# A change to a kernel

A Trainium2 kernel in Tile. Each change is traced through the code before it is run; then its result is given, and at the end why.

## The inputs

From the reference program:

~~~python
D_MODEL = 2048
BATCH = 1
SEQ = 512
DEPTH = 1
HEAD_DIM = 64
D_MIX = D_MODEL
SWA_HEADS = D_MIX // (2 * HEAD_DIM)
SWA_KV_HEADS = SWA_HEADS // 4
SB_HEADS = D_MIX // (2 * HEAD_DIM)
GQA_GROUP = SWA_HEADS // SWA_KV_HEADS
WINDOW = 128
BLOCK = 128
N_BUCKETS = 32
MAX_DISTANCE = 128
D_FF = 4 * D_MODEL
EPS = 1e-6
SWA_Q_W = SWA_HEADS * HEAD_DIM
SWA_KV_W = SWA_KV_HEADS * HEAD_DIM
SB_W = SB_HEADS * HEAD_DIM
D_IN = SWA_Q_W + 2 * SWA_KV_W + 3 * SB_W
D_CAT = SWA_Q_W + SB_W
kernel_name = "hymba_swa_sink_stickbreaking_sqrelu"
_drawn_inputs = setup_inputs
def setup_inputs(seed: int = 0) -> dict:
    key = jax.random.key(seed)
    ks = jax.random.split(key, 13)
    f32 = jnp.float32
    x = jax.random.normal(ks[0], (BATCH, SEQ, D_MODEL), f32)
    norm_attn_g = 1.0 + 0.02 * jax.random.normal(ks[1], (DEPTH, D_MODEL), f32)
    w_in = jax.random.normal(ks[2], (DEPTH, D_MODEL, D_IN), f32) * D_MODEL ** -0.5
    q_norm_g = 1.0 + 0.02 * jax.random.normal(ks[3], (DEPTH, HEAD_DIM), f32)
    k_norm_g = 1.0 + 0.02 * jax.random.normal(ks[4], (DEPTH, HEAD_DIM), f32)
    sinks = 0.5 * jax.random.normal(ks[5], (DEPTH, SWA_HEADS), f32)
    rel_bias = 0.5 * jax.random.normal(ks[6], (N_BUCKETS, SWA_HEADS), f32)
    swa_out_g = 1.0 + 0.02 * jax.random.normal(ks[7], (DEPTH, SWA_Q_W), f32)
    sb_out_g = 1.0 + 0.02 * jax.random.normal(ks[8], (DEPTH, SB_W), f32)
    w_out = jax.random.normal(ks[9], (DEPTH, D_CAT, D_MODEL), f32) * D_CAT ** -0.5
    norm_mlp_g = 1.0 + 0.02 * jax.random.normal(ks[10], (DEPTH, D_MODEL), f32)
    w_up = jax.random.normal(ks[11], (DEPTH, D_MODEL, D_FF), f32) * D_MODEL ** -0.5
    w_down = jax.random.normal(ks[12], (DEPTH, D_FF, D_MODEL), f32) * D_FF ** -0.5
    return {"x": x, "norm_attn_g": norm_attn_g, "w_in": w_in, "q_norm_g": q_norm_g,
            "k_norm_g": k_norm_g, "sinks": sinks, "rel_bias": rel_bias,
            "swa_out_g": swa_out_g, "sb_out_g": sb_out_g, "w_out": w_out,
            "norm_mlp_g": norm_mlp_g, "w_up": w_up, "w_down": w_down}
def setup_inputs(seed=0):
    import zlib
    import numpy as np
    out = dict(_drawn_inputs(seed))
    spreads = {}
    factors = {'q_norm_g': 4.68,
     'k_norm_g': 5.938,
     'sinks': 31.144,
     'swa_out_g': 76.833,
     'sb_out_g': 80.678,
     'norm_mlp_g': 14.3}
    for name, (base, spread) in spreads.items():
        noise = np.random.default_rng([zlib.crc32(name.encode()), seed]).standard_normal(out[name].shape)
        drawn = base * np.exp(spread * noise) if base else spread * noise
        out[name] = __import__('jax').numpy.asarray(drawn.astype(out[name].dtype))
    for name, factor in factors.items():
        out[name] = (out[name] * factor).astype(out[name].dtype)
    return out
~~~

## The kernel

This version passes the check below. Parts that the changes do not touch are left out, as marked.

~~~python
import math
from collections import deque
from contextlib import ExitStack
from functools import partial
import numpy as np
import concourse.bass as bass
import concourse.tile as tile
from concourse import mybir
from concourse._compat import with_exitstack
F32 = mybir.dt.float32
F32R = mybir.dt.float32r
AF = mybir.ActivationFunctionType
ALU = mybir.AluOpType
AX = mybir.AxisListType
PSUM = bass.MemoryType.PSUM
DRAM = bass.MemoryType.DRAM
P = 128
T = 512
NT = T // P
D = 2048
KD = D // P
DFF = 8192
# ... lines 23 to 27 left out
EPS = 1e-6
# ... lines 29 to 32 left out
LN_SCALE = 2.0 ** -44
# ... lines 34 to 37 left out
    large = max_exact + (np.log(ratio) / math.log(128 / max_exact) * (NB - max_exact)).astype(np.int32)
    bucket = np.where(d < max_exact, d, np.minimum(large, NB - 1))
    e = np.zeros((NB + 1, RV), np.float32)
    for i in range(RV):
        dist = 255 - i
        if 0 <= dist < P:
            e[bucket[dist], i] = 1.0
        else:
            e[NB, i] = NEG
    return e
@with_exitstack
def hymba_layer(ctx: ExitStack, tc: tile.TileContext, x, norm_attn_g, w_in, q_norm_g, k_norm_g,
                sinks, rel_bias, swa_out_g, sb_out_g, w_out, norm_mlp_g, w_up, w_down, sel, eye, out):
    nc = tc.nc
    x, out = x[0], out[0]
    w_in, w_out, w_up, w_down = w_in[0], w_out[0], w_up[0], w_down[0]
    nc.scalar.preload_act_table_set("natural_log_exp_and_others")
# ... lines 55 to 70 stand in the diff
        nc.scalar.copy(out=hi, in_=st)
        nc.vector.tensor_tensor(out=lo, in0=st, in1=hi.bitcast(F32), op=ALU.subtract)
    def wchunk(load, name, perm=None):
        st = wst.tile([P, 2, 512], F32, tag="st", name=f"st_{name}")
        load(st)
        hi = whl.tile([P, 2, 512], F32R, tag="hi", name=f"hi_{name}")
        lo = whl.tile([P, 2, 512], F32R, tag="lo", name=f"lo_{name}")
        if perm is None:
            split(st, hi, lo)
        else:
            src, dst = perm
            for kk in range(2):
                s, h, l = src(st[:, kk]), dst(hi[:, kk]), dst(lo[:, kk])
                nc.scalar.copy(out=h, in_=s)
                nc.vector.tensor_tensor(out=l, in0=s, in1=h.bitcast(F32), op=ALU.subtract)
        return hi, lo
    def cols(w, c0):
        v = w.rearrange("(k p) c -> p k c", p=P)
        return lambda c: (lambda st: nc.sync.dma_start(out=st, in_=v[:, 2 * c:2 * c + 2, c0:c0 + 512]))
    def mm3(ps, a, b, first, last):
        (ah, al), (bh, bl) = a, b
        nc.tensor.matmul(ps, ah, bh, start=first, stop=False)
        nc.tensor.matmul(ps, ah, bl, start=False, stop=False)
        nc.tensor.matmul(ps, al, bh, start=False, stop=last)
    ident = const.tile([P, P], F32, name="ident")
    nc.scalar.dma_start(out=ident, in_=eye)
    NG = 50
    gT = const.tile([P, NG], F32, name="gT")
    gin = wk.tile([16, P], F32, tag="wb", name="gin")
    nc.scalar.dma_start(out=gin, in_=norm_attn_g.rearrange("o (k p) -> (o k) p", p=P))
    xv = x.rearrange("(t p) c -> p t c", p=P)
    ss1 = const.tile([P, NT, 4], F32, name="ss1")
    hT = []
    kv_src = cols(w_in, O1)
    def xblock(n):
        xb = wtp.tile([P, NT, 512], F32, tag="wt", name=f"xb{n}")
        if n == 0:
            nc.sync.dma_start(out=xb[:, :, 0:256], in_=xv[:, :, 0:256])
            kv_parts.append(wchunk(kv_src(0), "kv0"))
            nc.sync.dma_start(out=xb[:, :, 256:512], in_=xv[:, :, 256:512])
        else:
            nc.sync.dma_start(out=xb, in_=xv[:, :, n * 512:(n + 1) * 512])
        return xb
    def xpose(n, xb):
        for kk in range(4):
            k = 4 * n + kk
# ... lines 117 to 123 stand in the diff
            hT.append(h)
    def xsquares(n, xb):
        for t in range(NT):
            junk = wk.tile([P, 512], F32, tag="wd", name=f"jx{n}_{t}")
            nc.scalar.activation(out=junk, in_=xb[:, t], func=AF.Square, accum_out=ss1[:, t, n:n + 1])
    kv_parts = []
    gps = bank("gps")
    nc.tensor.transpose(gps[:, 0:16], gin, ident[0:16, 0:16])
    nc.vector.tensor_copy(out=gT[:, 0:16], in_=gps[:, 0:16])
    xbs = [xblock(0)]
    ps_kv = [pp.tile([P, 512], F32, tag="pp", name=f"ps_kv{m}") for m in range(4)]
    def kv_products(n, parts):
        for cc, (hi, lo) in enumerate(parts):
            for m in range(4):
                ms = slice(m * P, (m + 1) * P)
                for kk in range(2):
                    k = 4 * n + 2 * cc + kk
                    mm3(ps_kv[m], (hi[:, kk, ms], lo[:, kk, ms]), (hT[k][:, 0], hT[k][:, 1]), k == 0, k == KD - 1)
    for n in range(4):
        if n:
            kv_parts = [wchunk(kv_src(2 * n), f"kv{2 * n}")]
        if n + 1 < 4:
            xbs.append(xblock(n + 1))
        kv_parts.append(wchunk(kv_src(2 * n + 1), f"kv{2 * n + 1}"))
# ... lines 148 to 151 left out
    graw = wk.tile([NG, P], F32, tag="wa", name="graw")
# ... lines 153 to 159 left out
    gps2 = bank("gps2")
    nc.tensor.transpose(gps2[:, 0:NG], graw, ident[0:NG, 0:NG])
    nc.vector.tensor_copy(out=gT[:, 16:NG], in_=gps2[:, 16:NG])
    nc.vector.tensor_scalar(out=gT[:, 48:49], in0=gT[:, 48:49], scalar1=0.125, scalar2=None, op0=ALU.mult)
    lnb = const.tile([P, 1], F32, name="lnb")
    nc.vector.memset(lnb, 0.5 * math.log(LN_SCALE))
    epsb = const.tile([P, 1], F32, name="epsb")
    nc.vector.memset(epsb, EPS * LN_SCALE)
    c15 = const.tile([P, 1], F32, name="c15")
    nc.vector.memset(c15, 1.5)
    ones2 = const.tile([P, 2], F32, name="ones2")
    nc.vector.memset(ones2, 1.0)
    bo32 = wk.tile([P, P], F32, tag="wb", name="bo32")
# ... lines 173 to 175 left out
    bo = const.tile([P, P], F32R, name="bo")
    nc.vector.tensor_copy(out=bo, in_=bo32)
    def rsqrt(ms, y, t1):
        nc.scalar.activation(out=y, in_=ms, func=AF.Ln, scale=LN_SCALE)
        nc.scalar.activation(out=y, in_=y, func=AF.Exp, scale=-0.5, bias=lnb)
        nc.scalar.square(out=t1, in_=y)
        nc.vector.tensor_tensor(out=t1, in0=ms, in1=t1, op=ALU.mult)
        nc.vector.tensor_scalar(out=t1, in0=t1, scalar1=-0.5, scalar2=1.5, op0=ALU.mult, op1=ALU.add)
        nc.vector.tensor_tensor(out=y, in0=y, in1=t1, op=ALU.mult)
    def rnorm(sums, n, r, name):
        ms = sm.tile([P, NT], F32, tag="ms", name=f"ms_{name}")
        t1 = sm.tile([P, NT], F32, tag="t1", name=f"t1_{name}")
        nc.vector.tensor_scalar(out=ms, in0=sums, scalar1=1.0 / n, scalar2=EPS, op0=ALU.mult, op1=ALU.add)
        rsqrt(ms, r, t1)
    def spread(r, dst, name):
        ps = bank(f"sp_{name}")
        for t in range(NT):
            nc.tensor.transpose(ps[:, t * P:(t + 1) * P], r[:, t:t + 1].broadcast_to([P, P]), ident)
        nc.vector.tensor_copy(out=dst, in_=ps)
    r1 = const.tile([P, NT], F32, name="r1")
# ... lines 196 to 202 stand in the diff
    nc.scalar.dma_start(out=sel_sb, in_=sel)
    rb = const.tile([NB + 1, NH], F32, name="rb")
    nc.vector.memset(rb, 1.0)
    nc.scalar.dma_start(out=rb[0:NB], in_=rel_bias)
    sink = const.tile([P, NH], F32, name="sink")
    nc.scalar.dma_start(out=sink, in_=sinks.broadcast_to([P, NH]))
    bps = bank("bps")
    nc.tensor.matmul(bps[0:NH, 0:RV], rb, sel_sb, start=True, stop=True)
    rv = wk.tile([NH, RV], F32, tag="we", name="rv")
    nc.vector.tensor_copy(out=rv, in_=bps[0:NH, 0:RV])
    skew = dram.tile([NH, P, RV], F32, name="skew")
    nc.scalar.dma_start(out=skew, in_=rv.rearrange("h (o i) -> h o i", o=1).broadcast_to([NH, P, RV]))
    def bias_ap(h):
        a = skew[h]
        return bass.AP(tensor=a.tensor, offset=a.offset + P - 1, ap=[[RV - 1, P], [1, 2 * P]])
    chains, units, flight, clock = [], deque(), deque(), [0]
    def enqueue(pair_units):
        for u in pair_units:
            units.append((clock[0] + LAG, u))
    def pump():
        clock[0] += 1
        chains[:] = [g for g in chains if next(g, None) is not None]
        if clock[0] % 2:
            begun = bool(units) and units[0][0] <= clock[0]
            if begun:
                begin, end = units.popleft()[1]
                begin()
                flight.append(end)
            flight.append(None) if not begun and flight else None
        elif len(flight) > 1:
            end = flight.popleft()
            if flight[0] is None:
                flight.clear()
            end()
# ... lines 237 to 239 left out
    def group_T(src, name, evac, perm=None, after=None):
        ps = [pp.tile([P, 512], F32, tag="pp", name=f"ps_{name}{m}") for m in range(4)]
        for c in range(KD // 2):
            hi, lo = wchunk(src(c), f"{name}{c}", perm)
            for m in range(4):
                ms = slice(m * P, (m + 1) * P)
                for kk in range(2):
                    k = 2 * c + kk
                    mm3(ps[m], (hi[:, kk, ms], lo[:, kk, ms]), (hT[k][:, 0], hT[k][:, 1]),
                        k == 0, k == KD - 1)
# ... lines 250 to 253 left out
        return [evac(m, ps[m]) for m in range(4)]
    def hilo(src, o):
        nc.scalar.copy(out=o[:, 0], in_=src)
        nc.gpsimd.tensor_tensor(out=o[:, 1], in0=src, in1=o[:, 0].bitcast(F32), op=ALU.subtract)
    def evacuated(ps, by, name):
        f = wk.tile([P, T], F32, tag="nf", bufs=4, name=f"f_{name}")
        nc.vector.scalar_tensor_tensor(out=f, in0=ps, scalar=by, in1=rbc, op0=ALU.mult, op1=ALU.mult)
        return f
    def normed(ps, gcol, name):
        qf = evacuated(ps, 1.0, name)
        o = qkp.tile([P, 2, T], F32R, tag="qk", name=f"hl_{name}")
        def chain():
            sq = wk.tile([P, T], F32, tag="wb", name=f"sq_{name}")
            nc.scalar.square(out=sq, in_=qf)
            sh = wk.tile([P, T], F32R, tag="wc", name=f"sh_{name}")
            nc.scalar.copy(out=sh, in_=sq)
            sl = wk.tile([P, T], F32R, tag="wd", name=f"sl_{name}")
            nc.vector.tensor_tensor(out=sl, in0=sq, in1=sh.bitcast(F32), op=ALU.subtract)
            for _ in range(CHAIN):
                yield True
            mp = bank(f"mp_{name}")
            nc.tensor.matmul(mp, bo, sh, start=True, stop=False)
            nc.tensor.matmul(mp, bo, sl, start=False, stop=True)
            y = wk.tile([P, T], F32, tag="wc", name=f"y_{name}")
            t1 = wk.tile([P, T], F32, tag="wd", name=f"qt_{name}")
            nc.scalar.activation(out=y, in_=mp, func=AF.Ln, scale=LN_SCALE, bias=epsb)
            nc.scalar.activation(out=y, in_=y, func=AF.Exp, scale=-0.5, bias=lnb)
            nc.scalar.square(out=t1, in_=y)
            nc.vector.scalar_tensor_tensor(out=t1, in0=mp, scalar=EPS, in1=t1, op0=ALU.add, op1=ALU.mult)
            nc.scalar.activation(out=t1, in_=t1, func=AF.Identity, scale=-0.5, bias=c15)
            nc.vector.scalar_tensor_tensor(out=qf, in0=qf, scalar=gT[:, gcol:gcol + 1], in1=y,
                                           op0=ALU.mult, op1=ALU.mult)
            nc.vector.tensor_tensor(out=qf, in0=qf, in1=t1, op=ALU.mult)
            hilo(qf, o)
        g = chain()
        next(g)
        chains.append(g)
        return o
    def scaled(ps, by, name):
        f = evacuated(ps, by, name)
        o = qkp.tile([P, 2, T], F32R, tag="qk", name=f"hl_{name}")
# ... lines 295 to 301 stand in the diff
        else:
            sq = wk.tile([P, T], F32, tag="we", name=f"osq{branch}_{c}")
            nc.scalar.square(out=sq, in_=av)
            nc.gpsimd.tensor_tensor(out=S[branch], in0=S[branch], in1=sq, op=ALU.add)
        if keep:
            return parts(av, branch, c)
        o = wk.tile([P, T], F32, tag="we", name=f"o{branch}_{c}")
        nc.scalar.copy(out=o, in_=av)
        nc.sync.dma_start(out=oscr[8 * branch + c], in_=o)
# ... lines 311 to 317 stand in the diff
        return o
    def fetch(branch, c):
        f = wk.tile([P, T], F32, tag="we", name=f"of{branch}_{c}")
        nc.sync.dma_start(out=f, in_=oscr[8 * branch + c])
        return parts(f, branch, c)
    def kv_evac(m, ps):
        if m < 2:
            return normed(ps, 49, f"k{m}")
        return evacuated(ps, 1.0, f"v{m}")
    kT0, kT1, vf0, vf1 = [kv_evac(m, ps_kv[m]) for m in range(4)]
    kT = [kT0, kT1]
    va = [vp.tile([P, KVW], F32, tag="v", name=f"va{t}") for t in range(NT)]
    def va_turn():
        yield True
        for t in range(NT):
            tr = bank(f"vt{t}")
            for m, f in enumerate((vf0, vf1)):
                nc.tensor.transpose(tr[:, m * P:(m + 1) * P], f[:, t * P:(t + 1) * P], ident)
            nc.vector.tensor_copy(out=va[t], in_=tr[:, 0:KVW])
    chains.append(va_turn())
    def swa_pair(g, m, q, turned):
# ... lines 339 to 341 left out
        bias = []
        def load_bias():
            bias.append(wk.tile([P, 2, 2 * P], F32, tag="bias", name=f"bias{c}"))
            for s in range(2):
                nc.sync.dma_start(out=bias[0][:, s], in_=bias_ap(heads[s]))
        prs_of = {}
        def scores(hf):
            sc = [bank(f"sc{c}_{hf}{s}") for s in range(2)]
            for nn in range(2):
# ... lines 351 to 353 left out
                for a, b in ((0, 0), (0, 1), (1, 0)):
                    for s in range(2):
                        rows = slice(s * DH, (s + 1) * DH)
# ... lines 357 to 360 left out
        def softmax(hf, sc):
            prs = []
            bt = bias[0]
            for s in range(2):
                h = heads[s]
                pr = wk.tile([P, 2, 256], F32, tag=("wa", "wb")[s], name=f"pr{c}_{hf}{s}")
                scv = sc[s].rearrange("p (n k) -> p n k", n=2)
                if hf == 0:
                    nc.gpsimd.memset(pr[:, 0, 0:P], NEG)
                    nc.vector.tensor_tensor(out=pr[:, 0, P:], in0=scv[:, 0, P:], in1=bt[:, s, P:], op=ALU.add)
                    nc.vector.tensor_tensor(out=pr[:, 1], in0=scv[:, 1], in1=bt[:, s], op=ALU.add)
                else:
                    nc.vector.tensor_tensor(out=pr, in0=scv,
                                            in1=bt[:, s:s + 1].broadcast_to([P, 2, 256]), op=ALU.add)
                mx = sm.tile([P, 2], F32, tag="mx", name=f"mx{c}_{hf}{s}")
                nc.vector.tensor_reduce(out=mx, in_=pr, axis=AX.X, op=ALU.max)
                nm = sm.tile([P, 2], F32, tag="nm", name=f"nm{c}_{hf}{s}")
                nc.vector.tensor_scalar(out=nm, in0=mx, scalar1=sink[:, h:h + 1], scalar2=-1.0,
                                        op0=ALU.max, op1=ALU.mult)
# ... lines 380 to 392 left out
        def turn(hf, prs):
            b0 = 1 if hf == 0 else 0
            f0 = 0 if hf == 0 else 3 * P
            for s in range(2):
                tr = bank(f"ptr{c}_{hf}{s}")
# ... lines 398 to 405 left out
        def end(hf):
# ... lines 407 to 429 left out
    def v_group(o):
        ps = [pp.tile([P, 512], F32, tag="pp", name=f"ps_v{o}{t}") for t in range(NT)]
        src = cols(w_in, O5 + 512 * o)
        for c in range(KD // 2):
            hi, lo = wchunk(src(c), f"v{o}_{c}")
            for t in range(NT):
                ts = slice(t * P, (t + 1) * P)
# ... lines 437 to 447 left out
    def sb_pair(c, q, k, vs, keep):
# ... lines 449 to 458 left out
        def weights(i, sc):
# ... lines 460 to 462 left out
            for s in range(2):
# ... lines 464 to 472 left out
                nc.vector.tensor_tensor_scan(out=a[:, ::-1], data0=ones2[:, 0:1].broadcast_to([P, w]),
                                             data1=b[:, ::-1], initial=0.0, op0=ALU.mult, op1=ALU.add)
                nc.vector.tensor_tensor(out=b, in0=z, in1=a, op=ALU.subtract)
                nc.gpsimd.affine_select(out=b[:, dg], in_=b[:, dg], pattern=[[-1, P]], compare_op=ALU.is_gt,
                                        fill=NEG, base=0, channel_multiplier=1)
                nc.scalar.activation(out=b, in_=b, func=AF.Exp)
                ws.append(b)
            return ws
        def turn(i, ws):
            w = (i + 1) * P
            for s in range(2):
                tr = bank(f"wtr{c}_{i}{s}")
                for j in range(i + 1):
                    nc.tensor.transpose(tr[:, j * P:(j + 1) * P], ws[s][:, j * P:(j + 1) * P], ident)
                nc.vector.tensor_copy(out=wt[s][:, 0:i + 1, i * P:w],
                                      in_=tr[:, 0:w].rearrange("p (j q) -> p j q", q=P))
        def begin(i):
            ws_of[i] = weights(i, scores(i))
        def end(i):
            if i == 0:
                wt.extend(wtp.tile([P, 4, 512], F32, tag="wt", name=f"wt{c}_{s}") for s in range(2))
            turn(i, ws_of.pop(i))
            if i < 3:
                return
            av = bank(f"bv{c}")
# ... lines 498 to 504 left out
            if o is not None:
                ohl[1, c] = o
        return [(partial(begin, i), partial(end, i)) for i in range(4)]
    ohl = {}
    def fetch_a(c):
        if c:
            ohl[0, c - 1] = fetch(0, c - 1)
    qkv = w_in[:, O3:O5].rearrange("(k p) (s c) -> p k s c", p=P, s=2)
    for o in range(2):
        vs = v_group(o)
        for hq in range(2):
            qd = 2 * o + hq
            def src(c, qd=qd):
                def load(st):
                    for kk in range(2):
                        nc.sync.dma_start(out=st[:, kk].rearrange("p (s c) -> p s c", s=2),
                                          in_=qkv[:, 2 * c + kk, :, qd * 256:(qd + 1) * 256])
                return load
            q0, q1, k0, k1 = group_T(src, f"qk{qd}_",
                                     lambda m, ps, qd=qd: scaled(ps, 0.125 if m < 2 else 1.0, f"b{qd}{m}"),
                                     after=fetch_a if qd == 3 else None)
            for pr, (q, k) in enumerate(((q0, k0), (q1, k1))):
                c = 2 * qd + pr
                enqueue(sb_pair(c, q, k, vs, keep=(qd == 3)))
    def branch_scale(b):
        ps = bank(f"rs{b}")
        for t in range(NT):
            nc.tensor.matmul(ps[:, 2 * t:2 * t + 2], S[b][:, t * P:(t + 1) * P], ones2, start=True, stop=True)
        r = const.tile([P, NT], F32, name=f"rb{b}")
        rnorm(ps[:, 0:2 * NT].rearrange("p (t o) -> p t o", o=2)[:, :, 0], QW, r, f"b{b}")
# ... lines 535 to 541 stand in the diff
                nc.sync.dma_start(out=st, in_=wo[:, 8 * b + 2 * c2:8 * b + 2 * c2 + 2, n * 512:(n + 1) * 512])
            hi, lo = wchunk(load, f"o{b}{n}{c2}")
            if ahead:
                ahead(c2)
            for t in range(NT):
                ts = slice(t * P, (t + 1) * P)
                for kk in range(2):
                    c = 2 * c2 + kk
                    oc = ohl[b, c]
# ... lines 551 to 556 stand in the diff
        def ahead(c2):
            for c in (2 * c2, 2 * c2 + 1):
                if (b, c) not in ohl:
                    ohl[b, c] = fetch(b, c)
        return ahead
    ra = branch_scale(0)
    def evac_a(n, t, ps):
        xs = wk.tile([P, 512], F32, tag="bias", name=f"xs{n}{t}")
        nc.sync.dma_start(out=xs, in_=xv[:, t, n * 512:(n + 1) * 512])
        nc.vector.scalar_tensor_tensor(out=xs, in0=ps, scalar=ra[:, t:t + 1], in1=xs, op0=ALU.mult, op1=ALU.add)
        nc.sync.dma_start(out=ascr[n, :, t], in_=xs)
    for n in range(4):
        out_group(0, n, evac_a, fetch_two(0) if n == 0 else fetch_two(1) if n == 3 else None)
# ... lines 570 to 655 stand in the diff
    given["eye"] = np.eye(P, dtype=np.float32)
    for name, a in given.items():
        arrays[f"in_{name}"] = a
        args.append(nc.dram_tensor(f"in_{name}", a.shape, mybir.dt.from_np(a.dtype), kind="ExternalInput").ap())
    args.append(nc.dram_tensor("out_0", (1, T, D), F32, kind="ExternalOutput").ap())
    with tile.TileContext(nc) as tc:
        hymba_layer(tc, *args)
    r = run_bass_kernel_spmd(nc, [arrays], core_ids=[0])
    return r.results[0]["out_0"]
~~~

## The check

Each version is built for the chip and then run in the instruction-level simulator with its race detector on. The run must end, and the outputs must be finite and agree with the reference within bounds. A version can fail by a data race, a semaphore race, a deadlock, NaN or inf, wrong values, a read of memory that it has not written, or a refusal by the build. The simulator fills memory that was never written with NaN and refuses most reads of bytes that still belong to an earlier tile. Tile gives a tile its slot at its first write; tiles of one tag take their slots in the order in which the code first writes them, while other ready work may be reordered; a deadlock over slots is found when the kernel is built.

## Change 1, to the kernel above

~~~diff
--- before.py
+++ after.py
@@ -55,16 +55,18 @@
     const = ctx.enter_context(tc.tile_pool(name="const", bufs=1))
     dram = ctx.enter_context(tc.tile_pool(name="dram", bufs=1, space=DRAM))
     wst = ctx.enter_context(tc.tile_pool(name="wst", bufs=4))
-    whl = ctx.enter_context(tc.tile_pool(name="whl", bufs=3))
-    big = ctx.enter_context(tc.tile_pool(name="big", bufs=KD))
+    whl = ctx.enter_context(tc.tile_pool(name="whl", bufs=4))
+    sm = ctx.enter_context(tc.tile_pool(name="sm", bufs=4))
     pp = ctx.enter_context(tc.tile_pool(name="pp", bufs=4, space=PSUM))
     pa = ctx.enter_context(tc.tile_pool(name="pa", bufs=4, space=PSUM))
-    sm = ctx.enter_context(tc.tile_pool(name="sm", bufs=4))
-    attn = ExitStack()
-    qkp = attn.enter_context(tc.tile_pool(name="qkp", bufs=7))
-    vp = attn.enter_context(tc.tile_pool(name="vp", bufs=8))
-    wtp = attn.enter_context(tc.tile_pool(name="wtp", bufs=2))
-    wk = attn.enter_context(tc.tile_pool(name="wk", bufs=2))
+    odd, even, attn = ExitStack(), ExitStack(), ExitStack()
+    big = {1: odd.enter_context(tc.tile_pool(name="big1", bufs=KD // 2)),
+           0: even.enter_context(tc.tile_pool(name="big0", bufs=KD // 2))}
+    once = attn.enter_context(tc.tile_pool(name="once", bufs=1, side="right"))
+    qkp = attn.enter_context(tc.tile_pool(name="qkp", bufs=7, side="right"))
+    vp = attn.enter_context(tc.tile_pool(name="vp", bufs=8, side="right"))
+    wtp = attn.enter_context(tc.tile_pool(name="wtp", bufs=2, side="right"))
+    wk = attn.enter_context(tc.tile_pool(name="wk", bufs=2, side="right"))
     def bank(name):
         return pa.tile([P, 512], F32, tag="pa", name=name)
     def split(st, hi, lo):
@@ -117,7 +119,7 @@
             tr = bank(f"xt{k}")
             for t in range(NT):
                 nc.tensor.transpose(tr[:, t * P:(t + 1) * P], xb[:, t, kk * P:(kk + 1) * P], ident)
-            h = big.tile([P, 2, T], F32R, tag="big", name=f"hT{k}")
+            h = big[k % 2].tile([P, 2, T], F32R, tag="big", name=f"hT{k}")
             nc.scalar.mul(out=h[:, 0], in_=tr, mul=gT[:, k:k + 1])
             nc.vector.scalar_tensor_tensor(out=h[:, 1], in0=tr, scalar=gT[:, k:k + 1],
                                            in1=h[:, 0].bitcast(F32), op0=ALU.mult, op1=ALU.subtract)
@@ -196,7 +198,7 @@
     r1s = sm.tile([P, NT], F32, tag="rs", name="r1s")
     nc.vector.tensor_reduce(out=r1s, in_=ss1, axis=AX.X, op=ALU.add)
     rnorm(r1s, D, r1, "r1")
-    rbc = const.tile([P, T], F32, name="rbc")
+    rbc = once.tile([P, T], F32, name="rbc")
     spread(r1, rbc, "r1")
     kv_products(3, kv_parts)
     sel_sb = wk.tile([NB + 1, RV], F32, tag="wc", name="sel_sb")
@@ -295,7 +297,7 @@
         hilo(f, o)
         return o
     oscr = dram.tile([2 * 8, P, T], F32, name="oscr")
-    S = [const.tile([P, T], F32, name=f"S{b}") for b in range(2)]
+    S = [once.tile([P, T], F32, name=f"S{b}") for b in range(2)]
     def finish_o(av, branch, c, keep=False):
         if c == 0:
             nc.scalar.square(out=S[branch], in_=av)
@@ -311,7 +313,7 @@
         return None
     def parts(src, branch, c):
         g = gT[:, 32 + 8 * branch + c:33 + 8 * branch + c]
-        o = big.tile([P, 2, T], F32R, tag="big", name=f"ohl{branch}_{c}")
+        o = big[branch].tile([P, 2, T], F32R, tag="big", name=f"ohl{branch}_{c}")
         nc.scalar.mul(out=o[:, 0], in_=src, mul=g)
         nc.vector.scalar_tensor_tensor(out=o[:, 1], in0=src, scalar=g, in1=o[:, 0].bitcast(F32),
                                        op0=ALU.mult, op1=ALU.subtract)
@@ -535,7 +537,7 @@
         return r
     wo = w_out.rearrange("(k p) n -> p k n", p=P)
     ascr = dram.tile([4, P, NT, 512], F32, name="ascr")
-    def out_group(b, n, evac, ahead=None):
+    def out_group(b, n, evac, ahead=None, between=None):
         ps = [pp.tile([P, 512], F32, tag="pp", name=f"ps_o{b}{n}{t}") for t in range(NT)]
         for c2 in range(4):
             def load(st, c2=c2):
@@ -551,6 +553,8 @@
                     mm3(ps[t], (oc[:, 0, ts], oc[:, 1, ts]), (hi[:, kk], lo[:, kk]), c == 0, c == 7)
                 if t % 2:
                     pump()
+            if between and c2 in (1, 2):
+                between(c2 - 1)
         for t in range(NT):
             evac(n, t, ps[t])
     def fetch_two(b):
@@ -570,86 +574,320 @@
     drain()
     rb_ = branch_scale(1)
     attn.close()
-    mp = ctx.enter_context(tc.tile_pool(name="mp", bufs=1))
-    ap = ctx.enter_context(tc.tile_pool(name="ap", bufs=8))
-    mw = ctx.enter_context(tc.tile_pool(name="mw", bufs=2))
-    x2 = [[mp.tile([P, 512], F32, name=f"x2_{n}{t}") for t in range(NT)] for n in range(4)]
-    ss2 = mp.tile([P, NT, 4], F32, name="ss2")
-    h2 = []
+    even.close()
+    HP = T // 2
+    KP = KD // 2
+    G = DFF // 256
+    x2scr = dram.tile([4, P, NT, 512], F32, name="x2scr")
+    ss2 = const.tile([P, NT, 4], F32, name="ss2")
+    rp = const.tile([P, NT], F32, name="rp")
+    hp = []
+    mlp = ExitStack()
+    tail = ExitStack()
+    for k in range(6):
+        hp.append(mlp.enter_context(tc.tile_pool(name=f"h2_{k}", bufs=1, side="right")))
+    sp = mlp.enter_context(tc.tile_pool(name="sp", bufs=2, side="right"))
+    xw = tail.enter_context(tc.tile_pool(name="xw", bufs=4, side="right"))
+    h2 = {}
+    xts = {}
     def evac_b(n, t, ps):
-        xt = x2[n][t]
+        xt = xw.tile([P, 512], F32, tag="xt", name=f"x2_{n}{t}")
         nc.sync.dma_start(out=xt, in_=ascr[n, :, t])
         nc.vector.scalar_tensor_tensor(out=xt, in0=ps, scalar=rb_[:, t:t + 1], in1=xt, op0=ALU.mult, op1=ALU.add)
-        junk = mw.tile([P, 512], F32, tag="junk", name=f"j2{n}{t}")
+        nc.sync.dma_start(out=x2scr[n, :, t], in_=xt)
+        junk = xw.tile([P, 512], F32, tag="junk", bufs=2, name=f"j2{n}{t}")
         nc.scalar.activation(out=junk, in_=xt, func=AF.Square, accum_out=ss2[:, t, n:n + 1])
+        xts[n, t] = xt
+        if n == 0:
+            if t < NT - 1:
+                return
+            ms = sm.tile([P, NT], F32, tag="ms", name="ms_rp")
+            nc.vector.tensor_scalar(out=ms, in0=ss2[:, :, 0], scalar1=1.0 / 512, scalar2=EPS,
+                                    op0=ALU.mult, op1=ALU.add)
+            nc.scalar.activation(out=rp, in_=ms, func=AF.Ln, scale=LN_SCALE)
+            nc.scalar.activation(out=rp, in_=rp, func=AF.Exp, scale=-0.5, bias=lnb)
+        for tt in range(NT) if n == 0 else (t,):
+            xs = xw.tile([P, 512], F32, tag="xs", bufs=8, name=f"xs2_{n}{tt}")
+            nc.scalar.mul(out=xs, in_=xts[n, tt], mul=rp[:, tt:tt + 1])
+            xts[n, tt] = xs
+    def turn_x2(n, kk, banks):
+        k = 2 * n + kk
+        hq = xw.tile([P, 8, HP], F32, tag="hq", bufs=2, name=f"hq{k}")
+        for r in range(2):
+            tr = banks.tile([P, 512], F32, tag="pa" if banks is pa else "pp", name=f"x2t{k}{r}")
+            c0 = (2 * kk + r) * P
+            for t in range(NT):
+                nc.tensor.transpose(tr[:, t * P:(t + 1) * P], xts[n, t][:, c0:c0 + P], ident)
+            g = gT[:, 16 + 2 * k + r:17 + 2 * k + r]
+            nc.scalar.mul(out=hq[:, 0::7] if r == 0 else hq[:, 1:3],
+                          in_=tr.rearrange("p (b t) -> p b t", b=2), mul=g)
+        for o, a, b in ((3, 7, 0), (4, 2, 3), (5, 2, 7), (6, 1, 4)):
+            nc.vector.tensor_tensor(out=hq[:, o], in0=hq[:, a], in1=hq[:, b], op=ALU.subtract)
+        hi = hp[k].tile([P, 7, HP], F32R, name=f"h2h{k}")
+        lo = hp[k].tile([P, 7, HP], F32R, name=f"h2l{k}")
+        split(hq[:, 0:7], hi, lo)
+        h2[k] = hi, lo
+    wu = w_up.rearrange("(k p) c -> p k c", p=P)
+    raws, sums, parts_u = {}, {}, {}
+    def u_load(i):
+        if i < G * KP // 2:
+            g, c = divmod(i, KP // 2)
+            st = wst.tile([P, 4, 256], F32, tag="st", name=f"st_u{i}")
+            nc.sync.dma_start(out=st, in_=wu[:, 4 * c:4 * c + 4, g * 256:(g + 1) * 256])
+            raws[i] = st.rearrange("p (a k) (r c) -> p a (k r) c", a=2, r=2)
+    def u_sums(i):
+        if i < G * KP // 2:
+            w = raws[i]
+            s_ = sp.tile([P, 2, 4, P], F32, tag="s", name=f"s_u{i}")
+            for o, a, b, op in ((s_[:, :, 0], w[:, :, 0], w[:, :, 2], ALU.add),
+                                (s_[:, :, 2], w[:, :, 1], w[:, :, 0], ALU.subtract),
+                                (s_[:, :, 1], s_[:, :, 0], w[:, :, 1], ALU.subtract),
+                                (s_[:, :, 3], w[:, :, 3], s_[:, :, 1], ALU.subtract)):
+                nc.gpsimd.tensor_tensor(out=o, in0=a, in1=b, op=op)
+            sums[i] = s_
+    def u_split(i):
+        if i < G * KP:
+            w, s_ = raws[i // 2][:, i % 2], sums[i // 2][:, i % 2]
+            hi = whl.tile([P, 7, P], F32R, tag="hi", name=f"hi_u{i}")
+            lo = whl.tile([P, 7, P], F32R, tag="lo", name=f"lo_u{i}")
+            split(w[:, 1:4], hi[:, 0:3], lo[:, 0:3])
+            split(s_, hi[:, 3:7], lo[:, 3:7])
+            parts_u[i] = hi, lo
+    U_PRODUCTS = ((0, 0, 0, 0), (2, 1, 1, 0), (1, 6, 3, 1), (3, 3, 2, 0), (5, 5, 2, 1), (4, 4, 1, 1), (6, 2, 3, 0))
+    def u_products(i, ps):
+        g, k = divmod(i, KP)
+        (wh, wl), (hh, hl) = parts_u.pop(i), h2[k]
+        begun = set()
+        for a, b, n, half in U_PRODUCTS:
+            o = ps[n][:, half * HP:(half + 1) * HP]
+            first = k == 0 and n not in begun
+            begun.add(n)
+            nc.tensor.matmul(o, wh[:, a], hh[:, b], start=first, stop=False, skip_group_check=True)
+            nc.tensor.matmul(o, wh[:, a], hl[:, b], start=False, stop=False, skip_group_check=True)
+            nc.tensor.matmul(o, wl[:, a], hh[:, b], start=False, stop=(k == KP - 1), skip_group_check=True)
+    ac = [dram.tile([7, P, 2, 4, HP], F32, name=f"ac{c}") for c in range(G // 4)]
+    def u_finish(g, ps, ew):
+        w, x_, y, z = [b.rearrange("p (h t) -> p h t", h=2) for b in ps]
+        p1 = ew.tile([P, HP], F32, tag="p1", name=f"p1_{g}")
+        e = ew.tile([P, 5, HP], F32, tag="e", name=f"e{g}")
+        u = ew.tile([P, 2, HP], F32, tag="u", name=f"u{g}")
+        nc.scalar.copy(out=p1, in_=w[:, 0])
+        nc.vector.tensor_tensor(out=e[:, 1::3], in0=p1.rearrange("p (o t) -> p o t", o=1).broadcast_to([P, 2, HP]),
+                                in1=x_, op=ALU.add)
+        yield
+        nc.vector.tensor_tensor(out=u, in0=e[:, 4:5].broadcast_to([P, 2, HP]), in1=y, op=ALU.add)
+        yield
+        nc.vector.tensor_tensor(out=e[:, 0:4:2], in0=u, in1=z, op=ALU.add)
+        nc.vector.tensor_tensor(out=e[:, 3], in0=u[:, 1], in1=y[:, 0], op=ALU.add)
+        a = ew.tile([P, 8, HP], F32, tag="a", name=f"a{g}")
+        nc.scalar.activation(out=a[:, 0:4], in_=e[:, 0:4], func=AF.Relu)
+        yield
+        nc.scalar.square(out=a[:, 0:4], in_=a[:, 0:4])
+        yield
+        nc.vector.tensor_tensor(out=a[:, 4], in0=a[:, 0], in1=a[:, 3], op=ALU.add)
+        nc.vector.tensor_tensor(out=a[:, 5], in0=a[:, 4], in1=a[:, 1], op=ALU.subtract)
+        yield
+        nc.vector.tensor_tensor(out=a[:, 6], in0=a[:, 1], in1=a[:, 0], op=ALU.subtract)
+        nc.vector.tensor_tensor(out=a[:, 7], in0=a[:, 2], in1=a[:, 5], op=ALU.subtract)
+        ah = ew.tile([P, 7, HP], F32R, tag="ah", name=f"ah{g}")
+        al = ew.tile([P, 7, HP], F32R, tag="al", name=f"al{g}")
+        nc.scalar.copy(out=ah, in_=a[:, 1:8])
+        yield
+        nc.vector.tensor_tensor(out=al, in0=a[:, 1:8], in1=ah.bitcast(F32), op=ALU.subtract)
+        yield
+        for half, part in enumerate((ah, al)):
+            nc.sync.dma_start(out=ac[g // 4][:, :, half, g % 4].rearrange("i p t -> p i t"), in_=part.bitcast(F32))
+        yield
+    def u_step(i, ps, finishing):
+        if i % 2 == 0:
+            u_load(i // 2 + 4)
+            u_sums(i // 2 + 2)
+        u_split(i + 2)
+        u_products(i, ps)
+        if finishing is not None:
+            next(finishing, None)
+    def u_begin(c2):
+        if c2 == 2:
+            for i in range(4):
+                u_load(i)
+            u_sums(0)
+        if c2 == 3:
+            u_sums(1)
+            u_split(0)
     for n in range(4):
-        out_group(1, n, evac_b)
-        for kk in range(4):
-            k = 4 * n + kk
-            tr = bank(f"x2t{k}")
-            for t in range(NT):
-                nc.tensor.transpose(tr[:, t * P:(t + 1) * P], x2[n][t][:, kk * P:(kk + 1) * P], ident)
-            h = big.tile([P, 2, T], F32R, tag="big", name=f"h2{k}")
-            g = gT[:, 16 + k:17 + k]
-            nc.scalar.mul(out=h[:, 0], in_=tr, mul=g)
-            nc.vector.scalar_tensor_tensor(out=h[:, 1], in0=tr, scalar=g, in1=h[:, 0].bitcast(F32),
-                                           op0=ALU.mult, op1=ALU.subtract)
-            h2.append(h)
-    r2 = mp.tile([P, 16], F32, name="r2")[:, 0:NT]
-    r2s = sm.tile([P, NT], F32, tag="rs", name="r2s")
-    nc.vector.tensor_reduce(out=r2s, in_=ss2, axis=AX.X, op=ALU.add)
-    rnorm(r2s, D, r2, "r2")
-    r2bc = mp.tile([P, T], F32, name="r2bc")
-    spread(r2, r2bc, "r2")
-    def up(f):
-        ps = [pp.tile([P, 512], F32, tag="pp", name=f"ps_u{f}{m}") for m in range(4)]
-        src = cols(w_up, 512 * f)
-        for c in range(KD // 2):
-            hi, lo = wchunk(src(c), f"u{f}_{c}")
-            for m in range(4):
-                ms = slice(m * P, (m + 1) * P)
-                for kk in range(2):
-                    k = 2 * c + kk
-                    mm3(ps[m], (hi[:, kk, ms], lo[:, kk, ms]), (h2[k][:, 0], h2[k][:, 1]), k == 0, k == KD - 1)
-        acts = []
-        for m in range(4):
-            u = mw.tile([P, T], F32, tag="u", name=f"u{f}{m}")
-            nc.vector.scalar_tensor_tensor(out=u, in0=ps[m], scalar=0.0, in1=r2bc, op0=ALU.max, op1=ALU.mult)
-            nc.scalar.square(out=u, in_=u)
-            a = ap.tile([P, 2, T], F32R, tag="a", name=f"a{f}{m}")
-            split(u, a[:, 0], a[:, 1])
-            acts.append(a)
-        return acts
-    wd = w_down.rearrange("(k p) n -> p k n", p=P)
-    def down(f, acts):
-        for n in range(4):
-            ps = [bank(f"ps_d{f}{n}{t}") for t in range(NT)]
-            for c in range(2):
-                hi, lo = wchunk(lambda st: nc.sync.dma_start(
-                    out=st, in_=wd[:, 4 * f + 2 * c:4 * f + 2 * c + 2, n * 512:(n + 1) * 512]), f"d{f}{n}{c}")
-                for t in range(NT):
-                    ts = slice(t * P, (t + 1) * P)
+        out_group(1, n, evac_b, ahead=u_begin if n == 3 else None,
+                  between=None if n == 0 else lambda kk, n=n: turn_x2(n - 1, kk, pa))
+    u_split(1)
+    odd.close()
+    left = ExitStack()
+    hp.extend(left.enter_context(tc.tile_pool(name=f"h2_{k}", bufs=1)) for k in (6, 7))
+    def u_banks(g):
+        pool, tag = ((pa, "pa"), (pp, "pp"))[g % 2]
+        return [pool.tile([P, 512], F32, tag=tag, name=f"ps_u{g}{m}") for m in range(4)]
+    ps = u_banks(0)
+    for i in range(KP):
+        if i in (3, 4):
+            turn_x2(3, i - 3, pp)
+        u_step(i, ps, None)
+    q2 = const.tile([P, NT], F32, name="q2")
+    ms2 = sm.tile([P, NT], F32, tag="ms", name="ms_2")
+    nc.vector.tensor_reduce(out=q2, in_=ss2, axis=AX.X, op=ALU.add)
+    nc.vector.tensor_scalar(out=ms2, in0=q2, scalar1=1.0 / D, scalar2=EPS, op0=ALU.mult, op1=ALU.add)
+    for _ in range(2):
+        nc.vector.tensor_tensor(out=ms2, in0=ms2, in1=rp, op=ALU.mult)
+    nc.vector.reciprocal(out=q2, in_=ms2)
+    tail.close()
+    ew = left.enter_context(tc.tile_pool(name="ew", bufs=1))
+    for g in range(1, G):
+        finishing = u_finish(g - 1, ps, ew)
+        ps = u_banks(g)
+        for i in range(g * KP, (g + 1) * KP):
+            u_step(i, ps, finishing)
+    finishing = u_finish(G - 1, ps, ew)
+    mlp.close()
+    NC = G // 4
+    rw = ctx.enter_context(tc.tile_pool(name="rw", bufs=6, side="right", reuse_waits="tile"))
+    t3 = ctx.enter_context(tc.tile_pool(name="t3", bufs=2, side="right", reuse_waits="tile"))
+    ab = ctx.enter_context(tc.tile_pool(name="ab", bufs=7, side="right", reuse_waits="tile"))
+    wd = w_down.rearrange("(g r p) n -> r p g n", r=2, p=P)
+    raw, tsum, act, parts_d = {}, {}, {}, {}
+    D_PRODUCTS = (("P1", 0, "B11", 0, False), ("P5", 3, "T1", 2, False), ("P7", 5, "T3", 3, False),
+                  ("P6", 4, "T2", 1, False), ("P2", 1, "B21", 0, True), ("P3", 6, "B22", 2, True),
+                  ("P4", 2, "T4", 3, True))
+    def d_load(cj, r):
+        if cj < 2 * NC:
+            c, j = divmod(cj, 2)
+            for h in range(2):
+                st = rw.tile([P, 2, 1024], F32, tag="rw", name=f"st_d{cj}{r}{h}")
+                nc.sync.dma_start(out=st, in_=wd[1 - r, :, 4 * c + 2 * h:4 * c + 2 * h + 2,
+                                                 j * 1024:(j + 1) * 1024])
+                for n in range(2):
+                    raw[cj, f"B{r + 1}{n + 1}", h] = st[:, :, n * 512:(n + 1) * 512]
+    def d_act(c, i):
+        if c < NC:
+            a = ab.tile([P, 2, 4, HP], F32R, tag="a", name=f"ad{c}{i}")
+            nc.sync.dma_start(out=a.bitcast(F32), in_=ac[c][i])
+            act[c, i] = a
+    def d_sum(cj, name):
+        if cj < 2 * NC:
+            a, b = {"T1": ("B12", "B11"), "T2": ("B22", "T1"), "T3": ("B22", "B12"), "T4": ("B21", "T2")}[name]
+            for h in range(2):
+                pool, tag = (t3, "t3") if name == "T3" else (wst, "st")
+                o = pool.tile([P, 2, 512], F32, tag=tag, name=f"{name}_{cj}{h}")
+                nc.gpsimd.tensor_tensor(out=o, in0=raw[cj, a, h], in1=raw[cj, b, h], op=ALU.subtract)
+                raw[cj, name, h] = o
+    def d_split(q):
+        if q < 14 * NC:
+            cj, s = divmod(q, 7)
+            for h in range(2):
+                hi = whl.tile([P, 2, 512], F32R, tag="hi", name=f"hi_d{q}{h}")
+                lo = whl.tile([P, 2, 512], F32R, tag="lo", name=f"lo_d{q}{h}")
+                split(raw[cj, D_PRODUCTS[s][2], h], hi, lo)
+                parts_d[q, h] = hi, lo
+    def d_take(q, banks):
+        cj, s = divmod(q, 7)
+        c, j = divmod(cj, 2)
+        name, _, _, b, _ = D_PRODUCTS[s]
+        last = c == NC - 1
+        def column(n, tt, i):
+            return 2 * j + n, 2 * i + tt
+        def done(o, n, t):
+            nc.sync.dma_start(out=out[t * P:(t + 1) * P, n * 512:(n + 1) * 512], in_=o)
+        def onto(o, n, t):
+            xt = x2p.tile([P, 512], F32, tag="x2", name=f"x2r{n}{t}")
+            nc.sync.dma_start(out=xt, in_=x2scr[n, :, t])
+            nc.vector.scalar_tensor_tensor(out=o, in0=o, scalar=q2[:, t:t + 1], in1=xt, op0=ALU.mult, op1=ALU.add)
+        target = {"P1": "U2", "P6": "U2", "P5": "C22", "P7": "C22", "P2": "C11", "P3": "C12", "P4": "C21"}[name]
+        n_, i_ = {"U2": (0, 0), "C22": (1, 1), "C11": (0, 0), "C12": (1, 0), "C21": (0, 1)}[target]
+        for tt in range(2):
+            o, ps = sums_d[target, j, tt], banks[b][tt]
+            n, t = column(n_, tt, i_)
+            if c == 0 and name not in ("P7", "P6"):
+                nc.scalar.copy(out=o, in_=ps)
+            elif last and name in ("P2", "P3", "P4"):
+                nc.vector.scalar_tensor_tensor(out=o, in0=ps, scalar=q2[:, t:t + 1], in1=o,
+                                               op0=ALU.mult, op1=ALU.add)
+                done(o, n, t)
+            else:
+                nc.vector.tensor_tensor(out=o, in0=o, in1=ps, op=ALU.add)
+        if not last:
+            return
+        for tt in range(2):
+            if name == "P1":
+                n, t = column(0, tt, 0)
+                onto(sums_d["C11", j, tt], n, t)
+            if name == "P6":
+                for target, n_, i_ in (("C22", 1, 1), ("C12", 1, 0), ("C21", 0, 1)):
+                    o = sums_d[target, j, tt]
+                    n, t = column(n_, tt, i_)
+                    nc.gpsimd.tensor_tensor(out=o, in0=o, in1=sums_d["U2", j, tt], op=ALU.add)
+                    onto(o, n, t)
+                    if target == "C22":
+                        done(o, n, t)
+    ORDER = [p[1] for p in D_PRODUCTS]
+    before = None
+    for cj in range(2 * NC):
+        c, j = divmod(cj, 2)
+        if cj == 0:
+            d_load(0, 0)
+            d_act(0, ORDER[0])
+            d_sum(0, "T1")
+            d_split(0)
+            d_load(0, 1)
+            for i in ORDER[1:]:
+                d_act(0, i)
+        banks = {}
+        for s, (name, ai, _, b, more) in enumerate(D_PRODUCTS):
+            q = 7 * cj + s
+            if s == 0:
+                d_load(cj + 1, 0)
+                d_sum(cj, "T3")
+            elif s == 1:
+                d_sum(cj, "T2")
+            elif s == 2:
+                d_load(cj + 1, 1)
+            elif s == 3:
+                d_sum(cj, "T4")
+            elif s == 5:
+                d_sum(cj + 1, "T1")
+            if j == 1 and s:
+                d_act(c + 1, ORDER[s - 1])
+            elif j == 0 and c and s == 0:
+                d_act(c, ORDER[6])
+            d_split(q + 1)
+            if before is not None:
+                d_take(*before)
+            if not more:
+                pool, tag = ((pa, "pa"), (pp, "pp"))[b // 2]
+                banks[b] = [pool.tile([P, 512], F32, tag=tag, name=f"ps_d{q}{tt}") for tt in range(2)]
+            a = act[c, ai]
+            for h in range(2):
+                bh, bl = parts_d.pop((q, h))
+                for tt in range(2):
+                    ts = slice(tt * P, (tt + 1) * P)
                     for kk in range(2):
-                        a = acts[2 * c + kk]
-                        mm3(ps[t], (a[:, 0, ts], a[:, 1, ts]), (hi[:, kk], lo[:, kk]),
-                            c == 0 and kk == 0, c == 1 and kk == 1)
-            for t in range(NT):
-                nc.vector.tensor_tensor(out=x2[n][t], in0=ps[t], in1=x2[n][t], op=ALU.add)
-                if f == DFF // 512 - 1:
-                    nc.sync.dma_start(out=out[t * P:(t + 1) * P, n * 512:(n + 1) * 512], in_=x2[n][t])
-    prev = None
-    for f in range(DFF // 512):
-        acts = up(f)
-        if prev is not None:
-            down(f - 1, prev)
-        prev = acts
-    down(DFF // 512 - 1, prev)
+                        al, ar = a[:, 0, 2 * h + kk, ts], a[:, 1, 2 * h + kk, ts]
+                        o = banks[b][tt]
+                        first, end = h == 0 and kk == 0 and not more, h == 1 and kk == 1
+                        nc.tensor.matmul(o, al, bh[:, kk], start=first, stop=False, skip_group_check=True)
+                        nc.tensor.matmul(o, al, bl[:, kk], start=False, stop=False, skip_group_check=True)
+                        nc.tensor.matmul(o, ar, bh[:, kk], start=False, stop=end, skip_group_check=True)
+            before = q, banks
+            if q == 0:
+                for _ in finishing:
+                    pass
+                left.close()
+                acc = ctx.enter_context(tc.tile_pool(name="acc", bufs=1, reuse_waits="tile"))
+                x2p = ctx.enter_context(tc.tile_pool(name="x2p", bufs=4, reuse_waits="tile"))
+                sums_d = {(n, j, tt): acc.tile([P, 512], F32, name=f"{n}_{j}{tt}")
+                          for n in ("U2", "C22", "C11", "C12", "C21") for j in range(2) for tt in range(2)}
+    d_take(*before)
 _INS = ['x', 'norm_attn_g', 'w_in', 'q_norm_g', 'k_norm_g', 'sinks', 'rel_bias', 'swa_out_g', 'sb_out_g',
         'w_out', 'norm_mlp_g', 'w_up', 'w_down']
 def kernel(**inputs):
     import concourse.bacc as bacc
     from concourse.bass_utils import run_bass_kernel_spmd
-    nc = bacc.Bacc("TRN2", target_bir_lowering=False, num_devices=1)
+    nc = bacc.Bacc("TRN2", target_bir_lowering=False, num_devices=1, dynamic_dma_scratch_size=1024)
     arrays, args = {}, []
     given = {n: np.ascontiguousarray(inputs[n]) for n in _INS}
     given["sel"] = bias_select()
~~~

### Trace

1. The hunks, in order.
 - Pools: `whl` goes from 3 to 4 buffers. `big` becomes two 8-slot pools, `big1` and `big0`. The attention pools move to `side="right"`, with a new `once` pool.
 - `hT{k}` goes to `big[k % 2]`, `ohl` to `big[branch]`, and `rbc` and `S` to `once`.
 - `out_group` gains `between`, called after chunks 1 and 2.
 - The MLP is rewritten. It has seven-product block multiplies for up (`U_PRODUCTS`, banks from `pa`/`pp` in turn) and down (`D_PRODUCTS`, four bank pairs). It adds DRAM tiles `x2scr` and `ac`, and weight tiles in `wst` tag `st` and `whl` tags `hi`/`lo`.
 - `dynamic_dma_scratch_size=1024`.

2. Left and right pool stacks. Do pools close in stack order? Right side: `attn` closes, then `h2_0..5`, `sp` and `xw` open. `tail.close()` removes `xw` before `mlp.close()`. Left side: `even.close()` removes `big0`, the top pool. `odd.close()` removes `big1` before `h2_6`, `h2_7` and `ew` open. `left.close()` precedes `acc`. The order nests.

3. Space, in KiB per partition, at the first MLP stage. `wst` 16, `whl` 32, `big1` 32, six `h2` pools at 2×7 = 84, `sp` 8. `xw` holds `xt` 8, `junk` 4, `xs` 16 and `hq` 16, which is 44. The sum is 216 KiB = 221184 bytes. The printed `const` and `sm` tiles add roughly 2.8 KB, giving about 224000. The Trainium skill's SBUF page gives 224 KiB active less the descriptor scratch. With 1024 bytes of scratch the limit is 229376 − 1024 = 228352, so this fits. At the overlap of up and down, left is 48 + 28 + 30 = 106 and right is 48 + 8 + 56 = 112. That is 218 KiB = 223232, plus about 2800 = about 226000, which also fits. Some attention and constant lines are left out, so that stage's total cannot be formed.

4. Is the up algebra right? `raws` orders its blocks w0=(K0,f0), w1=(K0,f1), w2=(K1,f0), w3=(K1,f1). With feature block 1 as first row, A11=w1, A12=w3, A21=w0, A22=w2. The sums are S1=w0+w2, S2=S1−w1, S3=w1−w0 and S4=w3−S2, matching `u_sums`. In `hq`, 0 and 7 are B11 and B12, and 1 and 2 are B21 and B22. Entries 3 to 6 are T1, T2, T3 and B21−T2. The products place P1 in bank 0; P2, P6 in bank 1; P5, P7 in bank 2; P3, P4 in bank 3. `u_finish` forms e1=P1+P2, e4=P1+P6, u=(e4+P5, e4+P7), e0=u0+P3, e2=u1+P4, e3=u1+P5. These are the Winograd formulas.

5. Does one half's start flag harm the other half of its bank? `first = k == 0 and n not in begun` is true once per bank and group. The PSUM page says the first matmul clears bits over the whole bank and that a later unflagged matmul overwrites where bits are clear. The second half's first product therefore overwrites and then accumulates. Bank 0's half 1 is never written, and only `w[:, 0]` is read. Each vector instruction in `u_finish` has one PSUM operand.

6. Is the down algebra consistent? a1, a2, a0, a3 serve as A11, A12, A21, A22, and a4 to a7 are S1 to S4. `wd[1 - r]` swaps the feature halves to match. P1+P2 share bank pair 0, P5+P3 pair 2 and P7+P4 pair 3. `d_take` collects U2=P1+P6 and C22=P5+P7, then adds U2 to C22, C12 and C21 on the last chunk. The scale `q2 = 1/(ms2·rp²)` undoes the provisional `rp` after squaring.

7. Bank slots. Groups alternate between `pa` and `pp`. `u_finish` has eight yields and each group gives eight `next` calls, so group g−1 is read out before its pool is wanted by g+1. In the down phase `banks[0]` comes from `pa`. `banks[2]` comes from `pp` after `for _ in finishing`, which empties group 31. No cycle shows there.

8. `wst` in steady state. At i=0 `u_load(4)` takes a slot of tag `st`. Tiles u0 to u3 hold four, and u0's readers are `u_sums(0)`, `u_split(0)` and `u_split(1)`, all written earlier. At i=2 `u_load(5)` needs u1, whose splits 2 and 3 were written at i=0 and i=1. This works, and uses all four slots exactly.

9. `wst` at the entry to that steady state: is there also room for the out-projection chunks? `out_group(1, 3, ...)` calls `hi, lo = wchunk(load, ...)` first and `ahead(c2)` afterwards, with `ahead=u_begin`. The first writes of tag `st` run:
 - c2=0, 1: st_o130 and st_o131. Both are released by their splits.
 - c2=2: st_o132, then `for i in range(4): u_load(i)` gives st_u0, st_u1, st_u2, st_u3.
 - c2=3: st_o133.
 Both shapes, [P,2,512] and [P,4,256], share pool `wst` and tag `st`, and the pool has `bufs=4`.

10. Who can release a slot for st_o133? Once st_o132 is split, u0 to u3 occupy all four slots. Each stays held until its last accessor:
 - u0: `u_sums(0)` is done at c2=2. `u_split(0)` is written in `u_begin(3)`, after the wchunk of st_o133. `u_split(1)` is written after the whole loop.
 - u1: `u_sums(1)` is in `u_begin(3)`, and splits 2 and 3 are in `u_step`.
 - u2 and u3: their readers all come later, in `u_step`.
 So the earliest release is u0's, and it needs `u_split(1)`.

11. Can the scheduler hoist `u_split(0)` and `u_split(1)` ahead of st_o133, since their data are ready? Both write new `whl` tiles under tag `hi` (`hi_u0`, `hi_u1`), the tag that `wchunk` uses for `hi_o133`. The code writes `hi_o133` before `hi_u0`, and first writes of one tag keep code order. `hi_o133` reads st_o133 through `nc.scalar.copy(out=hi, in_=st)`. The circle is st_o133 → release of u0 → `hi_u1` → `hi_u0` → `hi_o133` → st_o133. The fourth `whl` buffer does not break it, because the order of first writes binds rather than the count.

12. Could a u load be postponed behind st_o133 instead? st_u3 precedes st_o133 under tag `st`, so st_o133 cannot take its slot first. No other pool serves either load, and the guard `i < G * KP // 2` is 128, so all four loads really occur. No schedule escapes the circle.

13. Other places, briefly. `turn_x2(n - 1, kk, pa)` reads `xs` tiles of the previous block. Eight `xs` slots hold two blocks of four. `h2[6]` and `h2[7]` are produced at i=3 and i=4, before `u_products` at 6 and 7. `sums_d` and `x2p` are created at q=0, before the first `d_take` at q=1.

14. Weighing. The arithmetic, bank flags, pool nesting and formed space totals give no fault. The four early `u_load` calls leave no `st` slot for the last out-projection weight chunk, and tag order keeps the readers that would free one behind that same chunk. This is a certain slot cycle on every schedule, found while the kernel is built and before any value is computed. The forecast is a deadlock.

Verdict before the run: it deadlocks (chance of passing: 5 in 100).

### Result

The version deadlocked.

~~~text
DeadlockException: Deadlock detected!
Tile s_u2_7018 (needed by I-7019, InstTensorTensor from kernel.py::646) is waiting for a slot of tag 's' of pool 'sp' (bufs=2); all of that tag's slots are held by s_u0_6876, s_u1_6932.
Tile st_o133_6926 (needed by I-6927, InstDMACopy from kernel.py::544) is waiting for a slot of tag 'st' of pool 'wst' (bufs=4); all of that tag's slots are held by st_u0_6868, st_u1_6870, st_u2_6872, st_u3_6874.
If the tiles on a line above must be live at the same time, raise bufs= for their tag or give some of them another tag.
  line 899, in kernel: with tile.TileContext(nc) as tc:
~~~

## Trying a fix

Steps 9 to 11 found this. The message's st_u0 to st_u3 are the four holders of tag `st` in `wst` (bufs=4), and st_o133 waits on them. The line on s_u2, behind s_u0 and s_u1 in `sp` (bufs=2), follows, since their splits are stuck as well.

~~~diff
--- before.py
+++ after.py
@@ -709,8 +709,9 @@
     def u_begin(c2):
         if c2 == 2:
-            for i in range(4):
+            for i in range(3):
                 u_load(i)
             u_sums(0)
         if c2 == 3:
+            u_load(3)
             u_sums(1)
             u_split(0)
~~~

st_u0 to st_u2 hold three slots, so st_o133 takes the one that st_o132's split frees, and st_u3 follows once st_o133 is split. `u_load(4)` then needs only u0, whose splits precede it; s_u2 needs s_u0, freed by the same splits. No count or space grows. The down phase's rotations of `st`, `rw`, `hi` and the banks also close when counted. What remains is a later race or value fault that the deadlock hid. Chance of passing: 85 in 100.

The patched version passed the check.

The run confirms that moving one `u_load` behind the last out-projection chunk breaks the cycle, and that no later fault was hidden, though the patched version was not run on a chip. The patch cures the fault for the check with no added slot. It gives up only the earlier loading of u3; three loads stay early. The forecast's counts of the down phase were not tested apart.

## Why change 1 failed

First writes of one tag keep code order, a rule stated with the check. A prefetch may therefore fill a tag only if some holder's readers can run without the load still to come. Before the change `out_group(1, 3, ...)` had no `ahead`, and every `st` tile was loaded and split within one `wchunk` call, so no slot outlived its chunk.

On a chip. The build stops while the instructions are being ordered, so no program exists and nothing reaches a chip.

The trace in hindsight. The outcome was reached by the true cause. Steps 9 to 11 decided it, and they hold.

Step 5 is false in one clause: "Each vector instruction in `u_finish` has one PSUM operand". Four have one and five have none (the four writing `a[:, 4]` to `a[:, 7]`, and the one writing `al`), so the limit of one still holds.

Step 3 rests partly on left-out constants. The pass of the patched version settles for the simulator the doubts of steps 2 to 8 on space, block algebra, start flags and bank slots. The trace did not name the dependent wait on `s`.

To carry over. When a prefetch for the next phase shares a pool tag with the current phase's last loads, list that tag's first writes in code order. For each load, check that at least one slot is free or has readers that can all finish without waiting for that load, whether directly or through another shared tag.
